# A change to a kernel

A Trainium2 kernel in Tile. Each change is traced through the code before it is run; then its result is given, and at the end why.

## The inputs

From the reference program:

~~~python
D_MODEL = 2048
BATCH = 1
SEQ = 256
DEPTH = 1
HEAD_DIM = 64
N_Q_HEADS = 16
N_KV_HEADS = 2
GQA_GROUP = N_Q_HEADS // N_KV_HEADS
ATTN_WIDTH = N_Q_HEADS * HEAD_DIM
KV_WIDTH = N_KV_HEADS * HEAD_DIM
WINDOW = 128
BLOCK = 128
MIX_WIDTH = D_MODEL
CONV_WIDTH = MIX_WIDTH - ATTN_WIDTH
CONV_GROUP_SIZE = 64
N_CONV_GROUPS = CONV_WIDTH // CONV_GROUP_SIZE
CONV_KERNEL = 31
IN_WIDTH = ATTN_WIDTH + 2 * KV_WIDTH + 2 * CONV_WIDTH
D_FF = 5632
LN_EPS = 1e-5
DEEPNORM_ALPHA = (2.0 * DEPTH) ** 0.25
DEEPNORM_BETA = (8.0 * DEPTH) ** -0.25
ATTN_SCALE = 1.0 / math.sqrt(HEAD_DIM)
kernel_name = "hymba_swa_sink_conformer_conv_macaron_deepnorm"
_drawn_inputs = setup_inputs
def setup_inputs(seed: int = 0) -> dict:
    key = jax.random.key(seed)
    ks = jax.random.split(key, 24)
    L = DEPTH
    nrm = lambda k, shape, s: jax.random.normal(k, shape, jnp.float32) * s
    gain = lambda k, n: 1.0 + nrm(k, (L, n), 0.02)
    return {
        "x": nrm(ks[0], (BATCH, SEQ, D_MODEL), 1.0),
        "ffn1_w_gate": nrm(ks[1], (L, D_MODEL, D_FF), D_MODEL ** -0.5),
        "ffn1_w_up": nrm(ks[2], (L, D_MODEL, D_FF), D_MODEL ** -0.5),
        "ffn1_w_down": nrm(ks[3], (L, D_FF, D_MODEL), D_FF ** -0.5 * DEEPNORM_BETA),
        "ln1_g": gain(ks[4], D_MODEL),
        "ln1_b": nrm(ks[5], (L, D_MODEL), 0.02),
        "w_in": nrm(ks[6], (L, D_MODEL, IN_WIDTH), D_MODEL ** -0.5),
        "b_in": nrm(ks[7], (L, IN_WIDTH), 0.02),
        "attn_sinks": nrm(ks[8], (L, N_Q_HEADS), 0.5),
        "conv_dw_w": nrm(ks[9], (L, CONV_KERNEL, CONV_WIDTH), CONV_KERNEL ** -0.5),
        "conv_dw_b": nrm(ks[10], (L, CONV_WIDTH), 0.02),
        "conv_ln_g": gain(ks[11], CONV_WIDTH),
        "conv_ln_b": nrm(ks[12], (L, CONV_WIDTH), 0.02),
        "w_out": nrm(ks[13], (L, MIX_WIDTH, D_MODEL), MIX_WIDTH ** -0.5 * DEEPNORM_BETA),
        "b_out": nrm(ks[14], (L, D_MODEL), 0.02),
        "ln2_g": gain(ks[15], D_MODEL),
        "ln2_b": nrm(ks[16], (L, D_MODEL), 0.02),
        "ffn2_w_gate": nrm(ks[17], (L, D_MODEL, D_FF), D_MODEL ** -0.5),
        "ffn2_w_up": nrm(ks[18], (L, D_MODEL, D_FF), D_MODEL ** -0.5),
        "ffn2_w_down": nrm(ks[19], (L, D_FF, D_MODEL), D_FF ** -0.5 * DEEPNORM_BETA),
        "ln3_g": gain(ks[20], D_MODEL),
        "ln3_b": nrm(ks[21], (L, D_MODEL), 0.02),
    }
def setup_inputs(seed=0):
    import zlib
    import numpy as np
    out = dict(_drawn_inputs(seed))
    spreads = {}
    factors = {'ln1_g': 2.81,
     'b_in': 6.866,
     'attn_sinks': 48.72,
     'conv_dw_b': 6.252,
     'conv_ln_g': 102.507,
     'conv_ln_b': 102.192,
     'b_out': 29.601,
     'ln2_g': 2.712,
     'ln2_b': 2.874,
     'ln3_g': 23.669,
     'ln3_b': 22.844,
     'ln1_b': 5.714}
    for name, (base, spread) in spreads.items():
        noise = np.random.default_rng([zlib.crc32(name.encode()), seed]).standard_normal(out[name].shape)
        drawn = base * np.exp(spread * noise) if base else spread * noise
        out[name] = __import__('jax').numpy.asarray(drawn.astype(out[name].dtype))
    for name, factor in factors.items():
        out[name] = (out[name] * factor).astype(out[name].dtype)
    return out
~~~

## The kernel

This version passes the check below. Parts that the changes do not touch are left out, as marked.

~~~python
import math
from contextlib import ExitStack
import concourse.bass as bass
import concourse.tile as tile
from concourse import mybir
from concourse._compat import with_exitstack
from concourse.masks import make_identity
F32 = mybir.dt.float32
F32R = mybir.dt.float32r
BF16 = mybir.dt.bfloat16
I32 = mybir.dt.int32
AF = mybir.ActivationFunctionType
ALU = mybir.AluOpType
AX = mybir.AxisListType
PSUM = bass.MemoryType.PSUM
P = 128
D = 2048
S = 256
DFF = 5632
KT = D // P
JT = DFF // P
JA = 24
JG = 2
NC_ = D // 512
HD = 64
NT = 8
CK = 31
ALPHA = 2.0 ** 0.25
SCALE = 1.0 / math.sqrt(HD)
EPS = 1e-5
NEG = -1e30
RSQRT_SEED = float(0x5F3759DF)
RAW_BUFS = 4
RING = 8
LEAD = 7
SKEW = 6
BEHIND = 7
LAST = 8
BC = 6
ORDER = "ccqqccqqccqqcc"
CAP = 1.6
FILL = 4.0
CONV_AT = (1, 3, 1)
HB = 5
TURNS = 4
WARM = 15
POOL_FIRST = (2, 3)
POOL_SPLITS = range(8, 76)
ZB = 5
LN_AT = (
# ... lines 51 to 53 left out
ATT = ((1, 1, 3, 3, 6, 8, 9), (1, 2, 4, 4, 6, 8, 9))
ENGINES = {getattr(mybir.EngineType, e) for e in ("PE", "DVE", "Activation", "Pool", "SP")}
class Steps:
    def __init__(self, nc, pool, sources, head, pooled, xT, x_raw, xcat):
        self.nc, self.pool, self.sources, self.head, self.pooled = nc, pool, sources, head, pooled
        self.xT, self.x_raw, self.xcat = xT, x_raw, xcat
        self.loaded = self.open = self.whole = self.done = self.used = self.now = 0
        self.jobs, self.ready = [], {}
        self.later, self.background, self.backlog = [], None, 0.0
        self.most = len(sources)
        n = KT // 2
        self.order = [g * n + t for t in range(TURNS) for g in range(2)]
        self.order += [g * n + t for g in range(2) for t in range(TURNS, n)]
    def get_x(self, k0, nk):
        k = slice(k0, k0 + nk)
        src = self.xT[k0 // 2].rearrange("p (k n) -> p k n", k=2)
        self.nc.sync.dma_start(self.x_raw[:, k], src)
        self.jobs.append((None, self.x_raw[:, k], self.xcat[:, k]))
    def get(self, raw, n, at, width):
        src = self.sources[n][:, at : at + width] if n >= 4 else self.head[n, at // 512]
        self.nc.sync.dma_start(raw[:, at : at + width], src)
        self.jobs.append((n, raw[:, at : at + width], at))
    def raw(self):
        n = self.loaded
        self.loaded += 1
        self.open += 1
        return self.pool.tile([P, 1024], F32, tag="raw", name=f"raw{n}", bufs=RAW_BUFS)
# ... lines 81 to 96 left out
    def split(self):
        nc = self.nc
        n, raw, at = self.jobs.pop(0)
        if n is None:
            nc.scalar.copy(at[:, :, 0, :], raw)
            nc.vector.tensor_tensor(out=at[:, :, 1, :], in0=raw, in1=at[:, :, 0, :].bitcast(F32), op=ALU.subtract)
        else:
            if n not in self.ready:
                self.ready[n] = [
                    self.pool.tile([P, 1024], F32R, tag=t, name=f"{t}{n}", bufs=RING) for t in ("hi", "lo")
                ]
            cols = slice(at, at + raw.shape[1])
            hi, lo = (t[:, cols] for t in self.ready[n])
            nc.scalar.copy(hi, raw)
            eng = nc.gpsimd if n in self.pooled else nc.vector
            eng.tensor_tensor(out=lo, in0=raw, in1=hi.bitcast(F32), op=ALU.subtract)
            if eng is nc.vector:
                self.vector(1.16, 1.3)
            if cols.stop == 1024:
                self.whole = n + 1
        while self.jobs and self.jobs[0][0] == "free":
            self.jobs.pop(0)
            self.open -= 1
            self.load()
    def ahead(self, most):
        while most > 0 and self.jobs:
            n = self.jobs[0][0]
            if n is not None and n >= min(self.used + LEAD, self.done + RING, self.most):
                break
            self.split()
            most -= 1
    def take(self):
        n = self.used
        self.used += 1
        while n >= self.whole:
            self.split()
        return self.ready.pop(n)
    def release(self):
        self.done += 1
    def until(self, n=None):
        self.most = len(self.sources) if n is None else self.used + n
    def at(self, delay, work, after=False):
        self.later.append((self.now + delay, after, work))
    def vector(self, us, ready=0.0):
        self.backlog = max(self.backlog, ready) + us
    def tensor(self, us):
        self.backlog = max(0.0, self.backlog - us)
    def tick(self, us):
        self.tensor(us)
        if self.background is not None:
            self.background()
    def step(self, us=2.6):
        self.now += 1
        self.tensor(us)
        for after in (False, True):
            due = [x for x in self.later if x[0] <= self.now and x[1] == after]
            self.later = [x for x in self.later if not (x[0] <= self.now and x[1] == after)]
            for x in due:
                x[2]()
            if not after:
                self.ahead(2)
        if self.background is not None:
            self.background()
@with_exitstack
def hybrid_layer(
    ctx: ExitStack, tc: tile.TileContext, xT, head, x, wu1, wd1, win, wout, wu2, wd2,
    rows, ln_cols, b_in, b_tok, sinks, cw, cpar, out,
):
    nc = tc.nc
    const = ctx.enter_context(tc.tile_pool(name="const", bufs=1))
    small = ctx.enter_context(tc.tile_pool(name="small", bufs=4))
    wpool = ctx.enter_context(tc.tile_pool(name="wpool", bufs=1))
    act = ctx.enter_context(tc.tile_pool(name="act", bufs=1))
    psA = ctx.enter_context(tc.tile_pool(name="psA", bufs=2, space=PSUM))
    psB, psC = (ctx.enter_context(tc.tile_pool(name=n, bufs=2, space=PSUM)) for n in ("psB", "psC"))
    xcat = act.tile([P, KT, 2, S], F32R, tag="xcat", name="xcat0")
    sources = []
    def add_ffn(wu, wd):
        for j0, j1 in ((0, JA), (JA, JT)):
            for g in range(j0 // JG, j1 // JG):
                sources.extend(wu[g, q, h] for q in range(4) for h in range(2))
            for c in range(NC_):
                sources.extend(wd[c, g, h] for g in range(j0 // 4, j1 // 4) for h in range(2))
    add_ffn(wu1, wd1)
    first = len(sources)
    sources.extend(win[i, h] for i in range(26) for h in range(2))
    for half in (0, 1):
        for c in range(NC_):
            sources.extend(wout[c, 2 * half + g, h] for g in range(2) for h in range(2))
    second = len(sources)
    add_ffn(wu2, wd2)
    pooled = {first + i for i in POOL_SPLITS}
    for n in (first, second):
        pooled |= {n + i for i in POOL_FIRST}
    pooled.add(second + BEHIND - 1)
    xt = act.tile([P, 2, D], F32, tag="xt", name="xt")
    st = Steps(nc, wpool, sources, head, pooled, xT, xt.rearrange("p b (k n) -> p (b k) n", n=S), xcat)
    st.load()
    ones = act.tile([P, 1024], BF16, tag="z", name="ones", bufs=ZB)
    nc.vector.memset(ones[:, :256], 1.0)
    idle = psA.tile([P, 2, 512], F32, tag="gu", name="idle")
    for _ in range(WARM):
        nc.tensor.matmul(idle[:, 0, :256], ones[:, :P], ones[:, :256], start=True, stop=True)
    ident = const.tile([P, P], F32, name="ident")
    make_identity(nc, ident)
    mask = const.tile([P, 3 * P], BF16, name="mask")
    nc.gpsimd.memset(mask, 0.0)
    for lo_, base, mult, step in ((0, 0, 1, -1), (P, -1, -1, 1), (2 * P, 0, 1, -1)):
        nc.gpsimd.affine_select(
            out=mask[:, lo_ : lo_ + P], in_=mask[:, lo_ : lo_ + P], compare_op=ALU.is_ge,
            fill=NEG, base=base, pattern=[[step, P]], channel_multiplier=mult,
        )
    bias = const.tile([P, 26], F32, name="bias")
    cw_sb = const.tile([P, NT, CK], F32, name="cw_sb")
    cp_sb = const.tile([P, 3, NT], F32, name="cp_sb")
    psink = const.tile([P, NT, 2, 2], F32, name="psink")
    nsink = const.tile([P, NT, 2, 2], F32, name="nsink")
    def load_constants():
        nc.sync.dma_start(bias, b_in)
        nc.sync.dma_start(cw_sb, cw)
        nc.sync.dma_start(cp_sb, cpar)
        nc.sync.dma_start(
            psink, sinks.rearrange("t b h -> (t b h)").partition_broadcast(P).rearrange("p (t b h) -> p t b h", t=NT, b=2)
        )
        nc.gpsimd.tensor_scalar(out=nsink, in0=psink, scalar1=-1.0, scalar2=None, op0=ALU.mult)
        nc.gpsimd.tensor_scalar(out=bias[:, 18:], in0=bias[:, 18:], scalar1=0.5, scalar2=None, op0=ALU.mult)
        nc.gpsimd.tensor_scalar(out=cw_sb, in0=cw_sb, scalar1=0.5, scalar2=None, op0=ALU.mult)
    def load_tokens(b):
        nc.sync.dma_start(xt[:, b], x[b * P : (b + 1) * P, :])
        st.at(4, lambda: nc.scalar.mul(xt[:, b], xt[:, b], ALPHA))
    def row_chunk(r, c, name):
        t = act.tile([P, 512], F32, tag="bc", name=name, bufs=BC)
        nc.sync.dma_start(t, rows[r, c * 512 : (c + 1) * 512].partition_broadcast(P))
        return t
    waiting = []
    def settle():
        if waiting:
            waiting.pop(0)()
    def evacuate(ps, b, c, factor, stats, stay=False, at=0):
        width = ps.shape[1]
        x_ = xt[:, b, c * 512 + at : c * 512 + at + width]
        y = ps if stay else x_
        nc.vector.scalar_tensor_tensor(out=y, in0=ps, scalar=factor, in1=x_, op0=ALU.mult, op1=ALU.add)
        st.vector(0.66, 0.3)
        if stats is not None:
            settle()
            w = 512 * NC_ // stats[b].shape[1]
            for g in range(0, width, w):
                nc.vector.bn_stats(out=stats[b][:, (512 * c + at + g) // w, :], in_=y[:, g : g + w])
    def new_stats(name, parts=1):
        tiles = [small.tile([P, NC_ * (1 + b), 6], F32, tag=f"st{b}", name=f"{name}{b}", bufs=1) for b in range(2)]
        return [t[:, : NC_ * (parts if b else 1)] for b, t in enumerate(tiles)]
    def rsqrt(var, y, between=()):
        v = small.tile([P, 1], F32, tag="rs_v", name="rs_v")
        w = small.tile([P, 1], F32, tag="rs_w", name="rs_w")
        t = small.tile([P, 1], F32, tag="rs_t", name="rs_t")
# ... lines 253 to 263 left out
    def norm_to_features(b, stats, par, gcol, xc):
# ... lines 265 to 267 left out
        def turn(c):
            if c % 2 == 0:
                tps.append(psA.tile([P, 2, 4, P], F32, tag="gu", name=f"tp{b}_{c}"))
            tp = tps[c // 2][:, c % 2]
            for k in range(4):
                nc.tensor.transpose(tp[:, k], zs[c][:, k * P : (k + 1) * P], ident)
        def scale(c):
            tp = tps[c // 2][:, c % 2]
            k4, cols = slice(4 * c, 4 * c + 4), slice(b * P, (b + 1) * P)
            full = zs[c].rearrange("p (k n) -> p k n", k=4)
            for k in range(4):
                g, be = (lnp[:, gcol + n, 4 * c + k : 4 * c + k + 1] for n in range(2))
                nc.scalar.activation(full[:, k], tp[:, k], AF.Identity, scale=g, bias=be)
            nc.scalar.copy(xc[:, k4, 0, cols], full)
            waiting.append(lambda: nc.vector.tensor_tensor(
                out=xc[:, k4, 1, cols], in0=full, in1=xc[:, k4, 0, cols].bitcast(F32), op=ALU.subtract
            ))
        def centre(c):
            zs[c] = act.tile([P, 512], F32, tag="z", name=f"z{b}_{c}", bufs=ZB)
            nc.vector.scalar_tensor_tensor(
                out=zs[c], in0=xt[:, b, c * 512 : (c + 1) * 512], scalar=mv[:, 0:1],
                in1=rp.to_broadcast([P, 512]), op0=ALU.subtract, op1=ALU.mult,
            )
# ... lines 291 to 295 left out
        rp = (psB, psC)[b].tile([P, 512], F32, tag="acc", name=f"rp{b}")[:, 0:1]
        nc.vector.tensor_copy(rp, r)
        for at, plan in LN_AT[b].items():
# ... lines 299 to 304 left out
        def scale():
            for b in range(2):
                nc.vector.tensor_scalar(
                    out=par[:, b, 3:4], in0=par[:, b, 2:3], scalar1=ALPHA, scalar2=None, op0=ALU.mult
                )
                nc.vector.tensor_scalar(
                    out=par[:, b, 1:2], in0=par[:, b, 0:1], scalar1=par[:, b, 3:4], scalar2=-1.0,
                    op0=ALU.mult, op1=ALU.mult,
                )
# ... lines 314 to 332 left out
    def norm_to_rows(b, stats, par, gb, store, kept):
# ... lines 334 to 337 left out
        def parts(c):
            at = 0
            for y in ins[c]:
                yield y, slice(at, at + y.shape[1])
                at += y.shape[1]
        def scaled(c):
            for y, cols in parts(c):
                nc.vector.scalar_tensor_tensor(
                    out=y, in0=y, scalar=mv[:, 0:1], in1=gb[c][0][:, cols], op0=ALU.subtract, op1=ALU.mult
                )
        def last(c):
            for y, cols in parts(c):
                nc.vector.scalar_tensor_tensor(
                    out=ys[c][:, cols], in0=y, scalar=r, in1=gb[c][1][:, cols], op0=ALU.mult, op1=ALU.add
                )
            store(b, c, ys[c], nc.sync)
        if b == 0:
            scaled(0)
            rsqrt(mv[:, 1:2], r, [lambda c=c: scaled(c) for c in range(1, NC_)])
        else:
            s = small.tile([P, 1], F32, tag="rs_v", name="rs_s")
            w = small.tile([P, 1], F32, tag="rs_w", name="rs_w")
            t = small.tile([P, 1], F32, tag="rs_t", name="rs_t")
            y = small.tile([P, 1], F32, tag="rs_y", name="rs_y")
            nc.scalar.activation(s, mv[:, 1:2], AF.Sqrt, bias=eps)
            nc.vector.tensor_scalar(out=w, in0=mv[:, 1:2], scalar1=EPS, scalar2=-0.5, op0=ALU.add, op1=ALU.mult)
            nc.vector.tensor_scalar(out=par[:, b, 3:4], in0=mv[:, 0:1], scalar1=-1.0, scalar2=None, op0=ALU.mult)
            nc.scalar.activation(ys[0], ys[0], AF.Identity, bias=par[:, b, 3:4])
            nc.vector.reciprocal(y, s)
            nc.gpsimd.tensor_scalar(out=t, in0=y, scalar1=y, scalar2=w, op0=ALU.mult, op1=ALU.mult)
            nc.gpsimd.tensor_scalar(out=r, in0=t, scalar1=1.5, scalar2=y, op0=ALU.add, op1=ALU.mult)
            nc.gpsimd.tensor_tensor(out=ys[0], in0=ys[0], in1=gb[0][0], op=ALU.mult)
            nc.scalar.mul(ys[0], ys[0], r)
            nc.gpsimd.tensor_tensor(out=ys[0], in0=ys[0], in1=gb[0][1], op=ALU.add)
        if b == 0:
            for c in range(NC_):
                last(c)
        else:
            for work, c in ((scaled, 1), (scaled, 2), (last, 1), (last, 2), (scaled, 3)):
                work(c)
            last(3)
            store(b, 0, ys[0], nc.scalar)
    def mm3(ps, s_hi, s_lo, m_hi, m_lo, start, stop):
        nc.tensor.matmul(ps, s_hi, m_hi, start=start, stop=False)
        nc.tensor.matmul(ps, s_hi, m_lo, start=False, stop=False)
        nc.tensor.matmul(ps, s_lo, m_hi, start=False, stop=stop)
    def token_mm(ps, lhs, k0, t, nk, b, w):
        for q in range(2):
            k = 2 * t + q
            at = (slice(None), k0 + k, slice(b * P, (b + 1) * P))
            n = slice(q * 512, (q + 1) * 512)
            mm3(ps, lhs[0][at], lhs[1][at], w[0][:, n], w[1][:, n], k == 0, k == nk - 1)
    def token_mm_part(ps, lhs, t, nk, b, w, low):
        for q in range(2):
            k = 2 * t + q
            at = (slice(None), k, slice(b * P, (b + 1) * P))
            n = slice(q * 512, (q + 1) * 512)
            if low:
                nc.tensor.matmul(ps, lhs[1][at], w[0][:, n], start=False, stop=k == nk - 1)
            else:
                nc.tensor.matmul(ps, lhs[0][at], w[0][:, n], start=k == 0, stop=False)
                nc.tensor.matmul(ps, lhs[0][at], w[1][:, n], start=False, stop=False)
    def token_group(xc, skew):
        lhs = (xc[:, :, 0, :], xc[:, :, 1, :])
        ps = [(psB, psC)[b].tile([P, 512], F32, tag="acc", name=f"grp{b}") for b in range(2)]
        held = []
        for b in range(2 if skew else 0):
            for t in range(skew):
                if b == 0:
                    held.append(st.take())
                token_mm_part(ps[b], lhs, t, KT, b, held[t], False)
                if t > 0:
                    token_mm_part(ps[b], lhs, t - 1, KT, b, held[t - 1], True)
                    if b == 1:
                        st.release()
                if t == skew - 1:
                    token_mm_part(ps[b], lhs, t, KT, b, held[t], True)
                    if b == 1:
                        st.release()
                st.step()
        for t in range(skew, KT // 2):
            w = st.take()
            for b in range(2):
                token_mm(ps[b], lhs, 0, t, KT, b, w)
            st.release()
            st.step()
        return ps
    def first_groups(xc, done):
        lhs = (xc[:, :, 0, :], xc[:, :, 1, :])
        both = [[p.tile([P, 512], F32, tag="acc", name=f"grp{b}") for b, p in enumerate((psB, psC))]]
        gu = psA.tile([P, 2, 512], F32, tag="gu", name="grp")
        both.append([gu[:, 0], gu[:, 1]])
        n = 0
        while n < len(st.order):
            if n < 2 * TURNS:
                w = [st.take(), st.take()]
                t = st.order[n]
                for q in range(2):
                    for g in range(2):
                        if n + q == 0:
                            begin(both[g], lhs, w[g])
                            continue
                        for b in range(2):
                            k = 2 * t + q
                            at = (slice(None), k, slice(b * P, (b + 1) * P))
                            cols = slice(q * 512, (q + 1) * 512)
                            mm3(both[g][b], lhs[0][at], lhs[1][at], w[g][0][:, cols], w[g][1][:, cols], False, False)
                    if q == 0:
                        st.tick(2.72)
                for g in range(2):
                    st.release()
                    st.step(1.36)
                n += 2
                continue
            g, t = divmod(st.order[n], KT // 2)
            w = st.take()
            for b in range(2):
                token_mm(both[g][b], lhs, 0, t, KT, b, w)
            st.release()
            st.step()
            if t == KT // 2 - 1:
                done(g, both[g])
            n += 1
    def begin(ps, lhs, w):
        for i, (x_, y) in enumerate(((0, 0), (1, 0), (0, 1))):
            for b in range(2):
                nc.tensor.matmul(
                    ps[b], lhs[x_][:, 0, b * P : (b + 1) * P], w[y][:, :512], start=i == 0, stop=False
                )
    def tokens_by_pairs(lhs, k0, nk, factor):
        half = nk // 2
        for c in range(NC_):
            sums = [psB.tile([P, 512], F32, tag="acc", name=f"acc{b}") for b in range(2)]
            for t in range(0, half, 2):
                pair = []
                for b in range(2):
                    for n in range(2):
                        if b == 0:
                            pair.append(st.take())
                        token_mm(sums[b], lhs, k0, t + n, nk, b, pair[n])
                        if b == 1:
                            st.release()
                        if n == 0:
                            st.tick(1.36)
                    if t == half - 2:
                        evacuate(sums[b], b, c, factor, None)
                    st.step(1.36)
    def tokens_by(lhs, k0, nk, factor, stats, finish, kept=None, lag=0):
        half = nk // 2
        order = [(c, t) for c in range(NC_) for t in range(half)]
        skew = 0 if finish is None else SKEW if kept is None else LAST
        held, sums, halves = [], {}, []
        for n, (c, t) in enumerate(order):
            if t == 0:
                sums[c] = [psB.tile([P, 512], F32, tag="acc", name="acc0")]
                if kept is not None and c in (1, 2):
                    gu = psA.tile([P, 2, 512], F32, tag="gu", name="acc1")
                    sums[c].append(gu[:, 0])
                    halves.append(gu[:, 1, :256])
                else:
                    sums[c].append(psC.tile([P, 512], F32, tag="acc", name="acc1"))
                if kept is not None and c > 0:
                    kept[1, c] = [sums[c][1]] if c < NC_ - 1 else halves
            w = st.take()
            token_mm(sums[c][0], lhs, k0, t, nk, 0, w)
            if t == half - 1:
                evacuate(sums[c][0], 0, c, factor, stats)
            held.append((c, t, w))
            behind = lag if n < half - 1 else 0 if n < len(order) - skew else len(order)
            while len(held) > behind:
                c1, t1, w1 = held.pop(0)
                token_mm(sums[c1][1], lhs, k0, t1, nk, 1, w1)
                st.release()
            if t == half - 1 and not held:
                evacuate(sums[c][1], 1, c, factor, stats, kept is not None and c > 0)
            if n == len(order) - 1 and skew:
                finish(0)
            st.step()
        for n, (c, t, w) in enumerate(held):
            if kept is not None and n == skew - 2:
                for h, ps in enumerate(halves):
                    for _, t, w in held[n:]:
                        for q in range(2):
                            k = 2 * t + q
                            at = (slice(None), k0 + k, slice(P, 2 * P))
                            m = slice(q * 512 + h * 256, q * 512 + (h + 1) * 256)
                            mm3(ps, lhs[0][at], lhs[1][at], w[0][:, m], w[1][:, m], k == nk - 4, k == nk - 1)
                    evacuate(ps, 1, c, factor, stats, True, h * 256)
                for _ in range(2):
                    st.release()
                finish(1)
                break
            ends = kept is not None and n == skew - 3
            token_mm(sums[c][1], lhs, k0, t, 2 * t + 2 if ends else nk, 1, w)
            if ends:
                evacuate(sums[c][1], 1, c, factor, None)
            st.release()
            if t == half - 1:
                evacuate(sums[c][1], 1, c, factor, stats, kept is not None and c > 0)
            if n == skew - 1:
                finish(1)
            st.step()
    def ffn(xc, tag, skew, begun, prepare, finish, kept=None):
        with tc.tile_pool(name=f"ffn{tag}", bufs=2) as pool:
            for part, (j0, j1) in enumerate(((0, JA), (JA, JT))):
                n = j1 - j0
                hh = pool.tile([P, JA, S], F32R, tag="hh", name=f"hh{part}", bufs=1)
                hl = pool.tile([P, JA, S], F32R, tag="hl", name=f"hl{part}", bufs=1)
                def group(j, ps, hh=hh, hl=hl):
                    ht = pool.tile([P, 2, JG * P], F32, tag="ht", name="ht")
                    hf = pool.tile([P, JG, S], F32, tag="hf", name="hf")
                    for b in range(2):
                        sl = pool.tile([P, JG * P], F32, tag="sl", name="sl")
                        nc.scalar.activation(sl, ps[b][:, : JG * P], AF.Silu)
                        nc.vector.tensor_tensor(out=ht[:, b], in0=sl, in1=ps[b][:, JG * P :], op=ALU.mult)
                    def turn(f):
                        for t in range(4):
                            src = ht[32 * t : 32 * t + 32].rearrange("p b (j f n) -> p f b j n", j=JG, n=32)
                            dst = hf[32 * f : 32 * f + 32].rearrange("p j (b t n) -> p t b j n", b=2, n=32)
                            nc.vector.transpose(dst[:, t], src[:, f])
                    def split():
                        js = slice(j, j + JG)
                        nc.scalar.copy(hh[:, js], hf)
                        nc.vector.tensor_tensor(out=hl[:, js], in0=hf, in1=hh[:, js].bitcast(F32), op=ALU.subtract)
                    for f in range(4):
                        st.at(1 + f, lambda f=f: turn(f), True)
                    st.at(5, split, True)
                j = 0
                if xc is xcat and part == 0:
                    first_groups(xc, lambda g, ps: group(g * JG, ps))
                    begun()
                    j = 2 * JG
                while j < n:
                    first = part == 0 and j == 0
                    group(j, token_group(xc, skew if first else 0))
                    if first:
                        begun()
                    j += JG
                if part == 1:
                    prepare(pool)
                stats = new_stats(f"st{tag}", 1 if kept is None else 2) if part == 1 else None
                tokens_by((hh, hl), 0, n, 0.5, stats, (lambda b: finish(b, stats)) if part == 1 else None,
                          kept if part == 1 else None)
    def params(name):
        return small.tile([P, 2, 4], F32, tag=name, name=name, bufs=1)
    lnp = const.tile([P, 4, KT], F32, name="lnp")
    const.tile([P, 40], F32, name="fill")
    def begun1():
        load_constants()
        nc.sync.dma_start(lnp, ln_cols)
        for b in range(2):
            st.at(8 + 4 * b, lambda b=b: load_tokens(b))
    x1 = act.tile([P, KT, 2, S], F32R, tag="xcat", name="xcat1")
    par1, par2, par3 = params("par1"), params("par2"), params("par3")
    ffn(xcat, "1", 0, begun1, lambda pool: None, lambda b, s: norm_to_features(b, s, par1, 0, x1))
    x2 = mixer(tc, nc, locals())
    rows3, kept = [], {}
    eps = small.tile([P, 1], F32, tag="eps", name="eps", bufs=1)
    nc.gpsimd.memset(eps, EPS)
    def prepare3(pool):
        nc.scalar.activation(small.tile([P, 1], F32, tag="rs_v", name="rs_s"), eps, AF.Sqrt)
        for c in range(NC_):
            g = pool.tile([P, 512], F32, tag="g3", name=f"g3{c}", bufs=NC_)
            nc.sync.dma_start(g, rows[5, c * 512 : (c + 1) * 512].partition_broadcast(P))
            rows3.append((g, row_chunk(6, c, f"b3{c}")))
    def store(b, c, y, queue):
        queue.dma_start(out[b * P : (b + 1) * P, c * 512 : (c + 1) * 512], y)
    ffn(
        x2, "2", BEHIND, lambda: residuals(par2, 3, None, nc.vector, 4, 6), prepare3,
        lambda b, s: norm_to_rows(b, s, par3, rows3, store, kept), kept,
    )
def mixer(tc, nc, env):
    act, small, st = env["act"], env["small"], env["st"]
    psA, psB, psC = env["psA"], env["psB"], env["psC"]
    xt, x1, mm3, tokens_by = env["xt"], env["x1"], env["mm3"], env["tokens_by"]
    bias, cw_sb, cp_sb, nsink, psink = (env[k] for k in ("bias", "cw_sb", "cp_sb", "nsink", "psink"))
    ident, mask = env["ident"], env["mask"]
    blk = [slice(b * P, (b + 1) * P) for b in range(2)]
    with tc.tile_pool(name="mix", bufs=1) as pool:
        mh = pool.tile([P, 2 * NT, S], F32R, name="mh")
        ml = pool.tile([P, 2 * NT, S], F32R, name="ml")
        cv = pool.tile([P, NT, S], F32, name="cv")
        bk = act.tile([P, 512], F32, tag="bc", name="bk", bufs=BC)
        nc.sync.dma_start(bk, env["b_tok"].partition_broadcast(P))
        grp = env["token_group"](x1, SKEW)
        kvq = pool.tile([P, 2, 512], F32, name="kvq")
        kT = pool.tile([P, S], F32, name="kT")
        qTs = {t: pool.tile([P, S], F32, tag="qT", name="qT", bufs=3) for t in range(2)}
# ... lines 626 to 628 left out
        def turn_first():
            tq = psA.tile([P, 2, 512], F32, tag="gu", name="tq")
            for b in range(2):
                for n, col in enumerate((0, 2, 3)):
                    nc.tensor.transpose(
                        tq[:, n // 2, (n % 2) * S + b * P : (n % 2) * S + (b + 1) * P],
                        kvq[:, b, col * P : (col + 1) * P], ident,
                    )
            nc.scalar.copy(kT, tq[:, 0, :S])
            nc.scalar.copy(qTs[0], tq[:, 0, S:])
            nc.scalar.copy(qTs[1], tq[:, 1, :S])
            for i in range(2):
                st.at(1, lambda i=i: attend(i))
        st.at(1, turn_first)
        env["residuals"](env["par1"], 0, 2, nc.gpsimd, 3, 8)
# ... lines 644 to 659 left out
        def joined(ps, out, bias_col=None):
            part = pool.tile([P, S], F32, tag="sg", name="part", bufs=2)
            nc.scalar.copy(part, ps[:, S:])
            taps(FILL)
            if bias_col is None:
                nc.vector.tensor_tensor(out=out, in0=ps[:, :S], in1=part, op=ALU.add)
            else:
                nc.vector.scalar_tensor_tensor(
                    out=out, in0=ps[:, :S], scalar=bias_col, in1=part, op0=ALU.add, op1=ALU.add
                )
            st.vector(0.45, 0.9)
        hcs = [pool.tile([P, CK - 1 + S], F32, name=f"hc{i}") for i in range(HB)]
# ... lines 672 to 674 left out
        def start(lane, i, hc, taps_, ends):
            acc = psC.tile([P, 512], F32, tag="acc", name="conv")[:, :S]
            last = len(taps_) - 1 if ends else None
            lane.extend((k, n == 0, n == last, i, hc, acc) for n, k in enumerate(taps_))
            return acc
# ... lines 680 to 690 left out
        def taps(cap=CAP):
# ... lines 692 to 700 left out
            if not any(lanes) and len(starts) > NT:
                starts.pop()()
        def tap(k, first, last, i, hc, acc):
            out, x_, w = cv[:, i] if last else acc, hc[:, k : k + S], cw_sb[:, i, k : k + 1]
            if not first:
                nc.vector.scalar_tensor_tensor(out=out, in0=x_, scalar=w, in1=acc, op0=ALU.mult, op1=ALU.add)
            elif k == 0:
                nc.vector.tensor_scalar(
                    out=out, in0=x_, scalar1=w, scalar2=cp_sb[:, 0, i : i + 1], op0=ALU.mult, op1=ALU.add
                )
            else:
                nc.vector.tensor_scalar(out=out, in0=x_, scalar1=w, scalar2=None, op0=ALU.mult)
        def gate(i, ps):
            sg = pool.tile([P, S], F32, tag="sg", name="sg", bufs=2)
            joined(ps, ps[:, :S])
            nc.scalar.activation(sg, ps[:, :S], AF.Tanh, bias=bias[:, 18 + i : 19 + i], scale=0.5)
            return sg
        def glu(i, ps, sg):
            hc = hcs[i % HB]
            joined(ps, ps[:, :S], bias[:, 10 + i : 11 + i])
            nc.vector.scalar_tensor_tensor(
                out=hc[:, CK - 1 :], in0=sg, scalar=1.0, in1=ps[:, :S], op0=ALU.add, op1=ALU.mult
            )
            st.vector(0.42)
            todo.append((i, hc))
        spans = [slice(0, P), slice(P, 3 * P)]
        def attend(i):
            qT = qTs.pop(i)
            sc = psA.tile([P, 2, 512], F32, tag="gu", name="sc")
# ... lines 730 to 735 left out
            nm = small.tile([P, 2, 2], F32, tag="nm", name="nm")
            sm = small.tile([P, 2, 2], F32, tag="sm", name="sm")
            pr = pool.tile([P, 2, 3 * P], F32, tag="pr", name="pr", bufs=2)
            pT = pool.tile([P, 2, 3 * P], F32, tag="pT", name="pT", bufs=2)
# ... lines 740 to 756 left out
            def exps():
                for h in range(2):
                    for b in range(2):
                        nc.scalar.activation(
                            pr[:, h, spans[b]], sc[:, h, spans[b]], AF.Exp, bias=nm[:, b, h : h + 1], scale=SCALE,
                            accum_out=sm[:, b, h : h + 1],
                        )
                nc.scalar.activation(se, sk, AF.Exp)
            def shares():
                nc.vector.tensor_tensor(out=sm, in0=se, in1=sm, op=ALU.add)
                nc.vector.reciprocal(sm, sm)
                st.vector(0.4, 0.5)
            def divide():
                for h in range(2):
                    for b in range(2):
                        nc.scalar.mul(pr[:, h, spans[b]], pr[:, h, spans[b]], sm[:, b, h : h + 1])
            def turn():
                tp = psA.tile([P, 2, 512], F32, tag="gu", name="tp")
                for h in range(2):
                    for n in range(3):
                        nc.tensor.transpose(
                            tp[:, h, n * P : (n + 1) * P], pr[:, h, n * P : (n + 1) * P], ident
                        )
                nc.scalar.copy(pT, tp[:, :, : 3 * P])
                st.tensor(0.7)
                tps.append(tp)
            def values():
                o = tps[0][:, :, 3 * P :]
                st.tensor(0.9)
                rows = [slice(h * HD, (h + 1) * HD) for h in range(2)]
                for n, (ob, vb, start, stop) in enumerate(((0, 0, True, True), (1, 0, True, False), (1, 1, False, True))):
                    for h, r in enumerate(rows):
                        nc.tensor.matmul(o[r, ob], v[vb][:, r], pT[:, h, n * P : (n + 1) * P], start=start, stop=stop)
            def keep():
                o = tps[0][:, :, 3 * P :]
                m = [x_[:, i].rearrange("p (b n) -> p b n", b=2) for x_ in (mh, ml)]
                nc.scalar.copy(m[0], o)
                nc.vector.tensor_tensor(out=m[1], in0=o, in1=m[0].bitcast(F32), op=ALU.subtract)
                st.vector(0.4, 1.0)
# ... lines 796 to 799 left out
        st.background = taps
        nconv, nq = 0, 2
        for kind in ORDER:
            ps = psB.tile([P, 512], F32, tag="acc", name=f"in_{kind}")
            features(ps)
            if kind == "c":
                sg = gate(nconv, ps)
                st.step(1.13)
                ps = psB.tile([P, 512], F32, tag="acc", name="in_a")
# ... lines 809 to 811 left out
            else:
                qTs[nq] = pool.tile([P, S], F32, tag="qT", name="qT", bufs=3)
# ... lines 814 to 819 left out
        def channel_norm(b):
            tk = psA.tile([P, 2, 512], F32, tag="gu", name="tk")
            cst = small.tile([P, 2, 6], F32, tag="cst", name="cst")
            mv = small.tile([P, 2], F32, tag="mv", name=f"cmv{b}")
            r = small.tile([P, 1], F32, tag="cr", name=f"cr{b}")
# ... lines 825 to 828 left out
            def normed():
                for c in range(2):
                    nc.vector.bn_stats(out=cst[:, c], in_=tk[:, c])
                nc.vector.bn_aggr(out=mv, in_=cst.rearrange("p c s -> p (c s)"))
                env["rsqrt"](mv[:, 1:2], r)
                for c in range(2):
                    nc.vector.tensor_scalar(
                        out=cv[:, 4 * c : 4 * c + 4, blk[b]], in0=tk[:, c].rearrange("p (i n) -> p i n", i=4),
                        scalar1=mv[:, 0:1], scalar2=r, op0=ALU.subtract, op1=ALU.mult,
                    )
            def swish():
                zt = psA.tile([P, 2, 512], F32, tag="gu", name="zt")
                for i in range(NT):
                    nc.tensor.transpose(zt[:, i // 4, (i % 4) * P : (i % 4 + 1) * P], cv[:, i, blk[b]], ident)
                for c in range(2):
                    sw = act.tile([P, 4, P], F32, tag="z", name="sw", bufs=ZB)
                    for n in range(4):
# ... lines 846 to 849 left out
                        )
                    m = [x_[:, NT + 4 * c : NT + 4 * c + 4, blk[b]] for x_ in (mh, ml)]
                    nc.scalar.copy(m[0], sw)
                    nc.vector.tensor_tensor(out=m[1], in0=sw, in1=m[0].bitcast(F32), op=ALU.subtract)
            st.at(CONV_AT[0], normed)
            st.at(CONV_AT[1] + b, swish)
        def conv_end():
            if any(lanes) or todo:
                return taps()
            st.background = None
            channel_norm(0)
            st.at(CONV_AT[2], lambda: channel_norm(1))
        st.background = conv_end
        env["tokens_by_pairs"]((mh, ml), 0, NT, 1.0)
        while st.background is not None:
            st.step()
        while any(x_[0] - st.now < 8 for x_ in st.later):
            st.step()
        stats = env["new_stats"]("stm")
        x2 = act.tile([P, KT, 2, S], F32R, tag="xcat", name="xcat2")
        tokens_by(
            (mh, ml), NT, NT, 1.0, stats, lambda b: env["norm_to_features"](b, stats, env["par2"], 2, x2), lag=1
        )
    return x2
def _layout(inputs):
    import numpy as np
    f = {k: np.asarray(v) for k, v in inputs.items()}
    x = f["x"][0]
    def cols(w, n):
        return halves(w.reshape(KT, P, n, P).transpose(2, 1, 0, 3).reshape(n, P, KT * P))
    def halves(w):
        return w.reshape(w.shape[:-1] + (2, 1024)).swapaxes(-2, -3)
    def rows_of(w):
        n = w.shape[0] // (4 * P)
        m = w.shape[1] // 512
        return w.reshape(n, 4, P, m, 512).transpose(3, 0, 2, 1, 4).reshape(m, n, P, 2048)
    def steps_of(w):
        return halves(rows_of(w))
    def up(g, u):
        both = [w.reshape(D, JT // JG, 1, JG * P) for w in (g, u)]
        return steps_of(np.concatenate(both, axis=2).reshape(D, 2 * DFF))
    heads = np.stack([np.arange(NT), np.arange(NT) + NT], axis=1)
    qcols = (heads.reshape(-1)[:, None] * HD + np.arange(HD)).reshape(-1)
    order = np.concatenate([qcols, np.arange(1024, 3328)])
    w_in, b_in = f["w_in"][0][:, order], f["b_in"][0][order]
    win = cols(w_in, 26)
    seq, nc_, nq = [], 0, 2
    for kind in ORDER:
        if kind == "c":
            seq += [18 + nc_, 10 + nc_]
            nc_ += 1
        else:
            seq.append(nq)
            nq += 1
    wu1 = np.ascontiguousarray(up(f["ffn1_w_gate"][0], f["ffn1_w_up"][0]))
    n = KT // 2
    turns = [g * n + t for t in range(TURNS) for g in range(2)] + [g * n + t for g in range(2) for t in range(TURNS, n)]
    wu1[:2] = wu1[:2].reshape(2 * n, P, 1024)[turns].reshape(2, 4, 2, P, 1024)
    head = wu1[0, :2].reshape(4, P, 2, 512).transpose(0, 2, 1, 3)
    first = np.concatenate([np.arange(1024, 1280), np.arange(2 * P)])
    w_out = f["w_out"][0]
    w_out = np.concatenate([w_out[qcols], w_out[1024:]], axis=0)
    return {
        "xT": x.T.reshape(KT // 2, 2, P, S).transpose(0, 2, 1, 3).reshape(KT // 2, P, 2 * S),
        "head": head,
        "x": x,
        "wu1": wu1,
        "wd1": steps_of(f["ffn1_w_down"][0]),
        "win": np.concatenate([steps_of(w_in[:, first])[0], win[seq]]),
        "wout": steps_of(w_out),
        "wu2": up(f["ffn2_w_gate"][0], f["ffn2_w_up"][0]),
        "wd2": steps_of(f["ffn2_w_down"][0]),
        "rows": np.stack([f[k][0] for k in ("ln1_g", "ln1_b", "b_out", "ln2_g", "ln2_b", "ln3_g", "ln3_b")]),
        "ln_cols": np.stack(
            [f[k][0].reshape(KT, P).T for k in ("ln1_g", "ln1_b", "ln2_g", "ln2_b")], axis=1
        ),
        "b_in": b_in.reshape(26, P).T,
        "b_tok": b_in[first],
        "sinks": np.stack([f["attn_sinks"][0].reshape(2, NT).T] * 2, axis=1),
        "cw": f["conv_dw_w"][0].T.reshape(NT, P, CK).transpose(1, 0, 2),
        "cpar": np.stack([f[k][0].reshape(NT, P).T for k in ("conv_dw_b", "conv_ln_g", "conv_ln_b")], axis=1),
    }
def kernel(**inputs):
# ... lines 933 to 937 left out
    for name, a in _layout(inputs).items():
        a = np.ascontiguousarray(a)
        arrays[f"in_{name}"] = a
        args.append(nc.dram_tensor(f"in_{name}", a.shape, mybir.dt.from_np(a.dtype), kind="ExternalInput").ap())
    args.append(nc.dram_tensor("out_0", (S, D), F32, kind="ExternalOutput").ap())
# ... lines 943 to 945 left out
    r = run(nc, [arrays], core_ids=[0])
    return r.results[0]["out_0"].reshape(1, S, D)
~~~

## The check

Each version is built for the chip and then run in the instruction-level simulator with its race detector on. The run must end, and the outputs must be finite and agree with the reference within bounds. A version can fail by a data race, a semaphore race, a deadlock, NaN or inf, wrong values, a read of memory that it has not written, or a refusal by the build. The simulator fills memory that was never written with NaN and refuses most reads of bytes that still belong to an earlier tile. Tile gives a tile its slot at its first write; tiles of one tag take their slots in the order in which the code first writes them, while other ready work may be reordered; a deadlock over slots is found when the kernel is built. The race detector takes semaphore waits and drains, with what follows from them, as order. Queue order serves between TensorE's matmuls and transposes, except in the row-tile case below; on another engine it does not order a compute instruction's write after an earlier compute instruction's read, whatever the distance. It also counts as data races, when nothing orders them, two engines on one PSUM bank and 32-partition quadrant, reads included; two matmuls from different row tiles of one tiling mode into one bank and quadrant; and two Pool instructions in which different Q7 cores both read or both write the same 16 partitions, the cores being counted from each operand's start partition. A wait on an engine's compute instruction covers its earlier compute instructions. Most reads of SBUF or PSUM bytes last written under another tensor's name are refused, padding included.

## Change 1, to the kernel above

~~~diff
--- before.py
+++ after.py
@@ -19,7 +19,7 @@
 DFF = 5632
 KT = D // P
 JT = DFF // P
-JA = 24
+PARTS = ((0, 12), (12, 28), (28, 44))
 JG = 2
 NC_ = D // 512
 HD = 64
@@ -167,16 +167,23 @@
     small = ctx.enter_context(tc.tile_pool(name="small", bufs=4))
     wpool = ctx.enter_context(tc.tile_pool(name="wpool", bufs=1))
     act = ctx.enter_context(tc.tile_pool(name="act", bufs=1))
+    dram = ctx.enter_context(tc.tile_pool(name="dram", bufs=2, space=bass.MemoryType.DRAM))
     psA = ctx.enter_context(tc.tile_pool(name="psA", bufs=2, space=PSUM))
     psB, psC = (ctx.enter_context(tc.tile_pool(name=n, bufs=2, space=PSUM)) for n in ("psB", "psC"))
     xcat = act.tile([P, KT, 2, S], F32R, tag="xcat", name="xcat0")
     sources = []
+    def down_order(n):
+        half, held = n // 2, 2 if n == 12 else 0
+        order = [(c, t) for c in range(2) for t in range(half - held)]
+        order += [(c, t) for c in range(2) for t in range(half - held, half)]
+        if held == 0:
+            order.sort()
+        return order + [(c, t) for c in range(2, NC_) for t in range(half)]
     def add_ffn(wu, wd):
-        for j0, j1 in ((0, JA), (JA, JT)):
+        for j0, j1 in PARTS:
             for g in range(j0 // JG, j1 // JG):
                 sources.extend(wu[g, q, h] for q in range(4) for h in range(2))
-            for c in range(NC_):
-                sources.extend(wd[c, g, h] for g in range(j0 // 4, j1 // 4) for h in range(2))
+            sources.extend(wd[c, j0 // 4 + t // 2, t % 2] for c, t in down_order(j1 - j0))
     add_ffn(wu1, wd1)
     first = len(sources)
     sources.extend(win[i, h] for i in range(26) for h in range(2))
@@ -381,12 +388,16 @@
         nc.tensor.matmul(ps, s_hi, m_hi, start=start, stop=False)
         nc.tensor.matmul(ps, s_hi, m_lo, start=False, stop=False)
         nc.tensor.matmul(ps, s_lo, m_hi, start=False, stop=stop)
+    def block(x_, k, b):
+        if len(x_.shape) == 3:
+            return x_[:, k, b * P : (b + 1) * P]
+        return x_[:, k // 4, b, k % 4]
     def token_mm(ps, lhs, k0, t, nk, b, w):
         for q in range(2):
             k = 2 * t + q
-            at = (slice(None), k0 + k, slice(b * P, (b + 1) * P))
+            x_ = [block(y, k0 + k, b) for y in lhs]
             n = slice(q * 512, (q + 1) * 512)
-            mm3(ps, lhs[0][at], lhs[1][at], w[0][:, n], w[1][:, n], k == 0, k == nk - 1)
+            mm3(ps, *x_, w[0][:, n], w[1][:, n], k == 0, k == nk - 1)
     def token_mm_part(ps, lhs, t, nk, b, w, low):
         for q in range(2):
             k = 2 * t + q
@@ -484,7 +495,7 @@
                     st.step(1.36)
     def tokens_by(lhs, k0, nk, factor, stats, finish, kept=None, lag=0):
         half = nk // 2
-        order = [(c, t) for c in range(NC_) for t in range(half)]
+        order = down_order(nk)
         skew = 0 if finish is None else SKEW if kept is None else LAST
         held, sums, halves = [], {}, []
         for n, (c, t) in enumerate(order):
@@ -519,9 +530,9 @@
                     for _, t, w in held[n:]:
                         for q in range(2):
                             k = 2 * t + q
-                            at = (slice(None), k0 + k, slice(P, 2 * P))
+                            x_ = [block(y, k0 + k, 1) for y in lhs]
                             m = slice(q * 512 + h * 256, q * 512 + (h + 1) * 256)
-                            mm3(ps, lhs[0][at], lhs[1][at], w[0][:, m], w[1][:, m], k == nk - 4, k == nk - 1)
+                            mm3(ps, *x_, w[0][:, m], w[1][:, m], k == nk - 4, k == nk - 1)
                     evacuate(ps, 1, c, factor, stats, True, h * 256)
                 for _ in range(2):
                     st.release()
@@ -539,45 +550,60 @@
             st.step()
     def ffn(xc, tag, skew, begun, prepare, finish, kept=None):
         with tc.tile_pool(name=f"ffn{tag}", bufs=2) as pool:
-            for part, (j0, j1) in enumerate(((0, JA), (JA, JT))):
+            for part, (j0, j1) in enumerate(PARTS):
                 n = j1 - j0
-                hh = pool.tile([P, JA, S], F32R, tag="hh", name=f"hh{part}", bufs=1)
-                hl = pool.tile([P, JA, S], F32R, tag="hl", name=f"hl{part}", bufs=1)
-                def group(j, ps, hh=hh, hl=hl):
-                    ht = pool.tile([P, 2, JG * P], F32, tag="ht", name="ht")
-                    hf = pool.tile([P, JG, S], F32, tag="hf", name="hf")
+                ends = part == len(PARTS) - 1
+                hh, hl = (
+                    pool.tile([P, n // 4, 2, 4, P], F32R, tag=t, name=f"{t}{part}", bufs=1) for t in ("hh", "hl")
+                )
+                gated = []
+                def group(g, ps, hh=hh, hl=hl, gated=gated):
+                    if g % 2 == 0:
+                        gated[:] = [pool.tile([P, 4, 2, P], F32, tag="ht", name="ht")]
+                    f = slice(2 * (g % 2), 2 * (g % 2) + 2)
                     for b in range(2):
                         sl = pool.tile([P, JG * P], F32, tag="sl", name="sl")
                         nc.scalar.activation(sl, ps[b][:, : JG * P], AF.Silu)
-                        nc.vector.tensor_tensor(out=ht[:, b], in0=sl, in1=ps[b][:, JG * P :], op=ALU.mult)
-                    def turn(f):
+                        sides = (x_.rearrange("p (f n) -> p f n", f=2) for x_ in (sl, ps[b][:, JG * P :]))
+                        nc.vector.tensor_tensor(out=gated[0][:, f, b], in0=next(sides), in1=next(sides), op=ALU.mult)
+                    if g % 2:
+                        st.at(1, lambda ht=gated[0]: turn(g // 2, ht), True)
+                def turn(g, ht):
+                    hr = pool.tile([P, 4, 2 * P], F32, tag="ht", name="hr")
+                    nc.vector.transpose(hr.rearrange("p f n -> p (f n)"), ht.rearrange("p f b n -> p (f b n)"))
+                    st.vector(1.2)
+                    far = dram.tile([4, 32, 4, 2 * P], F32, tag="far", name="far")
+                    def write():
                         for t in range(4):
-                            src = ht[32 * t : 32 * t + 32].rearrange("p b (j f n) -> p f b j n", j=JG, n=32)
-                            dst = hf[32 * f : 32 * f + 32].rearrange("p j (b t n) -> p t b j n", b=2, n=32)
-                            nc.vector.transpose(dst[:, t], src[:, f])
-                    def split():
-                        js = slice(j, j + JG)
-                        nc.scalar.copy(hh[:, js], hf)
-                        nc.vector.tensor_tensor(out=hl[:, js], in0=hf, in1=hh[:, js].bitcast(F32), op=ALU.subtract)
-                    for f in range(4):
-                        st.at(1 + f, lambda f=f: turn(f), True)
-                    st.at(5, split, True)
+                            nc.sync.dma_start(far[:, :, t].rearrange("f r n -> r f n"), hr[32 * t : 32 * t + 32])
+                    def read():
+                        hf = pool.tile([P, 8 * P], F32, tag="ht", name="hf")
+                        nc.sync.dma_start(hf, far.rearrange("f r t n -> (f r) (t n)"))
+                        st.at(2, lambda: split(hf), True)
+                    def split(hf):
+                        full = hf.rearrange("p (t k i) -> p k t i", t=4, k=8)
+                        hi, lo = (x_[:, g].rearrange("p b j (t i) -> p (b j) t i", t=4) for x_ in (hh, hl))
+                        nc.scalar.copy(hi, full)
+                        nc.vector.tensor_tensor(out=lo, in0=full, in1=hi.bitcast(F32), op=ALU.subtract)
+                        st.vector(1.2)
+                    st.at(1, write, True)
+                    st.at(2, read, True)
                 j = 0
                 if xc is xcat and part == 0:
-                    first_groups(xc, lambda g, ps: group(g * JG, ps))
+                    first_groups(xc, group)
                     begun()
                     j = 2 * JG
                 while j < n:
                     first = part == 0 and j == 0
-                    group(j, token_group(xc, skew if first else 0))
+                    group(j // JG, token_group(xc, skew if first else 0))
                     if first:
                         begun()
                     j += JG
-                if part == 1:
-                    prepare(pool)
-                stats = new_stats(f"st{tag}", 1 if kept is None else 2) if part == 1 else None
-                tokens_by((hh, hl), 0, n, 0.5, stats, (lambda b: finish(b, stats)) if part == 1 else None,
-                          kept if part == 1 else None)
+                if ends:
+                    st.at(6, lambda: prepare(pool))
+                stats = new_stats(f"st{tag}", 1 if kept is None else 2) if ends else None
+                tokens_by((hh, hl), 0, n, 0.5, stats, (lambda b: finish(b, stats)) if ends else None,
+                          kept if ends else None)
     def params(name):
         return small.tile([P, 2, 4], F32, tag=name, name=name, bufs=1)
     lnp = const.tile([P, 4, KT], F32, name="lnp")
@@ -597,7 +623,7 @@
     def prepare3(pool):
         nc.scalar.activation(small.tile([P, 1], F32, tag="rs_v", name="rs_s"), eps, AF.Sqrt)
         for c in range(NC_):
-            g = pool.tile([P, 512], F32, tag="g3", name=f"g3{c}", bufs=NC_)
+            g = act.tile([P, 512], F32, tag="z", name=f"g3{c}", bufs=ZB)
             nc.sync.dma_start(g, rows[5, c * 512 : (c + 1) * 512].partition_broadcast(P))
             rows3.append((g, row_chunk(6, c, f"b3{c}")))
     def store(b, c, y, queue):
@@ -885,6 +911,8 @@
         return w.reshape(n, 4, P, m, 512).transpose(3, 0, 2, 1, 4).reshape(m, n, P, 2048)
     def steps_of(w):
         return halves(rows_of(w))
+    def turned(w):
+        return w.reshape(JT // 4, 4, 4, 32, D).swapaxes(1, 2).reshape(DFF, D)
     def up(g, u):
         both = [w.reshape(D, JT // JG, 1, JG * P) for w in (g, u)]
         return steps_of(np.concatenate(both, axis=2).reshape(D, 2 * DFF))
@@ -914,11 +942,11 @@
         "head": head,
         "x": x,
         "wu1": wu1,
-        "wd1": steps_of(f["ffn1_w_down"][0]),
+        "wd1": steps_of(turned(f["ffn1_w_down"][0])),
         "win": np.concatenate([steps_of(w_in[:, first])[0], win[seq]]),
         "wout": steps_of(w_out),
         "wu2": up(f["ffn2_w_gate"][0], f["ffn2_w_up"][0]),
-        "wd2": steps_of(f["ffn2_w_down"][0]),
+        "wd2": steps_of(turned(f["ffn2_w_down"][0])),
         "rows": np.stack([f[k][0] for k in ("ln1_g", "ln1_b", "b_out", "ln2_g", "ln2_b", "ln3_g", "ln3_b")]),
         "ln_cols": np.stack(
             [f[k][0].reshape(KT, P).T for k in ("ln1_g", "ln1_b", "ln2_g", "ln2_b")], axis=1
~~~

### Trace

1. The diff, hunk by hunk.
 - `PARTS` replaces `JA`: parts of 12, 16 and 16 feature blocks.
 - A DRAM pool `dram` (bufs=2) is added. `down_order` is added, and `add_ffn` streams `wd` in that order.
 - `block` is added; `token_mm` and the halves loop of `tokens_by` index `lhs` through it.
 - `tokens_by` takes its order from `down_order(nk)`.
 - In `ffn`, `hh`/`hl` become `[P, n//4, 2, 4, P]`. Tag "ht" now serves `ht`, `hr` and `hf`, each 4 KiB, on 2 slots. One 128-partition DVE transpose replaces sixteen small ones, followed by a round trip through DRAM tile `far`. `prepare` is deferred by 6 steps.
 - The `g3` tiles move from the ffn pool to `act` tag "z" (ZB = 5).
 - `turned` permutes the rows of both down weights.

2. Do values and weights still pair up? `ht[p,f,b,n]` holds token b·128+p and feature f·128+n of a group of four blocks. A 32×32 blockwise transpose gives `hr[32t+i, f, b·128+32m+j]` = token b·128+32t+j, feature f·128+32m+i. The Trainium skill states that the DVE transpose works as a grid of independent 32×32 blocks. `far[:, :, t].rearrange("f r n -> r f n")` receives `hr[32t:32t+32]`, so far[f,r,t,n'] = hr[32t+r,f,n']. The read `"f r t n -> (f r) (t n)"` puts partition 32f+r, column t·256+b·128+32m+j. `split` views the columns as (t k i) with k = 4b+m, and writes hh[32f+r, g, b, m, 32t+j]. Contraction block 4g+m, partition 32f+r, is therefore feature (4g+f)·128+32m+r.

3. `turned` reshapes rows to (11, f, m, 32, D) and swaps f with m: row (4g+m)·128+32f+r takes the original (4g+f)·128+32m+r. That is the same map. The part starts 0, 12 and 28 are multiples of 4, so `j0 // 4` = 0, 3, 7 stays aligned with `turn(g // 2)`, counted inside the part.

4. Stream order. For n=12: half 6, held 2, giving (0,0..3),(1,0..3),(0,4),(0,5),(1,4),(1,5), then c=2,3 with t=0..5: 24 entries. Sources use `wd[c, j0//4 + t//2, t%2]` in that same order, and `tokens_by` calls `take` once per entry. For 16, and for the mixer's NT=8, held=0 makes the list plain (c,t) order as before. Part 0 up sources are g=0..5, and the first two groups keep the `turns` order. The streams agree.

5. Is a block of `hh` read before its split is emitted? The last group of a part calls `st.at(1, turn)`; `turn` runs in step 1 of `tokens_by`, `write` in step 2, `read` in step 3 and `split` in step 5, that is, after entry n=4. For n=12 the last four blocks (t=4,5) are first read at entry 8. For n=16, t=6 comes at entry 6. Both follow the split in program order. Earlier splits land in step 5 of the next eight-step `token_group`.

6. Late binding: `split` uses `hh`, `hl` of the enclosing `ffn`, not the defaults of `group`. They are rebound only after that part's `tokens_by` (24 or 32 steps) has ended, and the last split runs in its step 5. `gated[0]` is bound by `ht=gated[0]`; `g` is local to each call.

7. Slots of tag "ht", 2 of them, first-write order ht0, hr0, hf0, ht1, hr1, hf1. ht0 takes slot 0 and hr0 slot 1; hf0 needs ht0, last read by the transpose, which is earlier. ht1 needs hr0, last read by the four writes to `far`. hr1 needs hf0, last read by its split, emitted before group 2 ends. No tile waits on something that comes after it, so no cycle exists. In `first_groups`, group(0) and group(1) fill one `ht` in order, with four steps between them.

8. DRAM: the four writes cover t=0..3 of `far` in full before the read. The skill warns that DMAs on one queue are not ordered among themselves and need the completion semaphore; Tile tracks RAW and WAR on tiles and supplies those waits, for `far` too. Shapes match, [32,4,256] both sides, and the read is [128,1024]; dtypes are F32 on both sides, so no cast arises on the SP queue.

9. Operand forms: `full` is [P,8,4,32] with steps 32, 256, 1, three free dims. The skill gives `tensor_tensor` three 3-D patterns; partitions are counted separately, so three fit. The gating product is [P,2,128] on all three operands with one PSUM input. The stationary operand `x_[:, k // 4, b, k % 4]` is 128 contiguous elements; mixer and group operands are 3-D and keep the old slice.

10. PSUM with n=12: c=0 and c=1 are open together, each in its own psB and psC bank (two each). Entry 9 evacuates c=0 and entry 11 c=1, before c=2 allocates. `start` is at k==0 per bank, so no group clears another's bits. With skew 0, `held` drains at each entry.

11. Last part, n=16, LAST=8: entries 24..31 (c=3, t=0..7) stay held, eight weight tiles against RING=8, as many as before. At held index 5, t=5 stops at k=11; `evacuate` adds it to `xt`. Index 6 runs t=6,7: k=12 == nk-4 starts and k=15 stops. The accumulation is complete. With SKEW=6 in the first FFN, c=3 t=2..7 are held.

12. Does `xt` get ready in time with a shorter part 0? In FFN 1, load and scale are emitted 12 and 16 steps after `begun1`; 4 groups × 8 = 32 steps precede `tokens_by`. In FFN 2, `residuals(..., 4, 6)` has 40 steps plus nine entries before the first `evacuate`. Its body is partly left out; four chunks at spacing 6 would end near step 34, earlier than 49.

13. `prepare` at step 6 of 32 comes well before `finish(0)` at entry 31, which reads `rows3`. Four `g3` tiles in five "z" slots: the mixer's `zs` and `sw` are consumed before. Does `norm_to_rows` take "z"? The lines defining `ys` are left out; `ys[0]` is updated in place for b=1 with no printed first write, which fits slices of `xt`. Nothing printed takes more "z" slots there.

14. Space: per partition the ffn pool had 48+4+4+2 KiB (+8 for `g3`), now 32+8+2. It shrinks.

15. Weighing: no fault follows from the printed lines. The riskiest new access is the read of `far` into `hf`, closed by Tile's tracking of the four writes that fill it; the permutation is closed by `turned`. Left-out timing in `residuals` and the unseen `ys` are what remains. The forecast is a pass.

Verdict before the run: it passes the check (chance of passing: 81 in 100).

### Result

The version passed the check. It also gave the right result on a Trainium2 chip.

## Why change 1 passed

A near version read memory that it had not written, or went out of bounds:

~~~text
RuntimeError: Attempt to read data for sbuf tensor hh2_3943 (id: 682) accessed memory that's potentially conflicting with
  - hh1_2085 (line 551, id: 364)
~~~

From that version to this one:

~~~diff
--- before.py
+++ after.py
@@ -20,5 +20,5 @@
 KT = D // P
 JT = DFF // P
-PARTS = ((0, 16), (16, 32), (32, 44))
+PARTS = ((0, 12), (12, 28), (28, 44))
 JG = 2
 NC_ = D // 512
@@ -173,10 +173,16 @@
     xcat = act.tile([P, KT, 2, S], F32R, tag="xcat", name="xcat0")
     sources = []
+    def down_order(n):
+        half, held = n // 2, 2 if n == 12 else 0
+        order = [(c, t) for c in range(2) for t in range(half - held)]
+        order += [(c, t) for c in range(2) for t in range(half - held, half)]
+        if held == 0:
+            order.sort()
+        return order + [(c, t) for c in range(2, NC_) for t in range(half)]
     def add_ffn(wu, wd):
         for j0, j1 in PARTS:
             for g in range(j0 // JG, j1 // JG):
                 sources.extend(wu[g, q, h] for q in range(4) for h in range(2))
-            for c in range(NC_):
-                sources.extend(wd[c, g, h] for g in range(j0 // 4, j1 // 4) for h in range(2))
+            sources.extend(wd[c, j0 // 4 + t // 2, t % 2] for c, t in down_order(j1 - j0))
     add_ffn(wu1, wd1)
     first = len(sources)
@@ -490,5 +496,5 @@
     def tokens_by(lhs, k0, nk, factor, stats, finish, kept=None, lag=0):
         half = nk // 2
-        order = [(c, t) for c in range(NC_) for t in range(half)]
+        order = down_order(nk)
         skew = 0 if finish is None else SKEW if kept is None else LAST
         held, sums, halves = [], {}, []
@@ -595,5 +601,5 @@
                     j += JG
                 if ends:
-                    prepare(pool)
+                    st.at(6, lambda: prepare(pool))
                 stats = new_stats(f"st{tag}", 1 if kept is None else 2) if ends else None
                 tokens_by((hh, hl), 0, n, 0.5, stats, (lambda b: finish(b, stats)) if ends else None,
~~~

The tightest spot is the last four-block group of each part. Its `turn` is queued by `st.at(1, ...)` after the final `token_group`. `write` then follows in step 2, `read` in step 3 and `split` in step 5, at the end of entry 4 of `tokens_by`. A matmul on that group must therefore come at entry 5 or later in code order; Tile orders accesses as the code issues them, so it cannot repair a read issued before its write.

With 16 blocks, the group is first read at t=6, entry 6. With 12 blocks it is needed at t=4. `down_order` takes `held` = 2, running (0,0..3) and (1,0..3) first, so t=4 comes at entry 8. `add_ffn` streams `wd` through the same function, so the weights still match.

The near version had plain order and a last part of 12, `(32, 44)`. Entry 4 read k=8, group 2 of `hh2`, one step before its split. The slot there still held `hh1`, and the message names exactly that pair: a read of `hh2` over bytes of `hh1`. The deciding rule, refusal of bytes last written under another tensor, comes from the check's text and the message. The new `PARTS` puts the 12-block part first; 12 blocks in plain order there is not run.

The trace in hindsight. Step 5 decided it: split after entry 4, first reads at entries 8 and 6. The near run confirms that this was the live risk.

Step 1 is false: "replaces sixteen small ones". The old code made 4 × 4 = 16 transposes per group; the new one covers two groups, so it replaces 32.

Step 15 calls the read of `far` the "riskiest new access"; the near run shows the riskier one is the matmul read of the last `hh` group, which step 5 had closed.

The pass settles the doubts in steps 12 and 13 for this version: `residuals`, the `ys` tiles and earlier uses of tag "z" rested on left-out lines or a guess.

To carry over. When a producer is deferred by a fixed number of steps and the part sizes change, count for each part the entry at which its last group is first read, and check that it lies after the step that writes it.
